# A change to a kernel

A Trainium2 kernel in Tile. Each change is traced through the code before it is run; then its result is given, and at the end why.

## The inputs

From the reference program:

~~~python
D_MODEL = 1024
BATCH = 1
SEQ = 512
DEPTH = 2
N_HEADS = 16
HEAD_DIM = D_MODEL // N_HEADS
N_KV_HEADS = 4
GROUP = N_HEADS // N_KV_HEADS
ROT_DIM = HEAD_DIM // 4
ROPE_THETA = 500000.0
WINDOW = 128
BLOCK = 128
CONV_WIDTH = D_MODEL
CONV_K = 3
D_FF = -(-8 * D_MODEL // (3 * 256)) * 256
Q_W = N_HEADS * HEAD_DIM
KV_W = N_KV_HEADS * HEAD_DIM
IN_COLS = Q_W + 2 * KV_W + 3 * CONV_WIDTH + 2 * D_MODEL
RMS_EPS = 1e-6
NEG_INF = -1e30
DEPTH_2 = 1
HEAD_DIM_2 = 64
N_MIXERS = 4
N_HEADS_TOTAL = D_MODEL // HEAD_DIM_2
HPM = N_HEADS_TOTAL // N_MIXERS
GW = HPM * HEAD_DIM_2
MIX_WIDTH = GW * N_MIXERS
DIFF_QK_DIM = HEAD_DIM_2 // 2
D_FF_2 = 2816
CONV_WIDTH_2 = 3
NUM_BUCKETS = 32
MAX_EXACT = NUM_BUCKETS // 2
MAX_DISTANCE = 128
N_BIAS_HEADS = 2 * HPM
Q_BLOCK = 128
CMP_LEN = 32
CMP_STRIDE = 16
SEL_LEN = 64
N_SEL = 16
WINDOW_2 = 512
FORCED_SCORE = 1.0e4
NEG = -1.0e30
EPS = 1e-6
P_IN = sum(SPLIT_SIZES)
_drawn_inputs = setup_inputs
def setup_inputs(seed=0):
    out = dict(first_inputs(seed))
    for name, value in second_inputs(seed + 1).items():
        if name != "x":
            out[name + "_2"] = value
    return out
def setup_inputs(seed=0):
    import zlib
    import numpy as np
    out = dict(_drawn_inputs(seed))
    spreads = {}
    factors = {'attn_sink': 8.0,
     'rel_bias_2': 4.963,
     'ada_b_2': 5.37,
     'norm_mix_g_2': 8.0,
     'norm_ffn_g_2': 8.0,
     'diff_qnorm_g_2': 8.0,
     'diff_knorm_g_2': 8.0,
     'diff_lambda_2': 29.287,
     'diff_subln_g_2': 51.162,
     'fox_qnorm_g_2': 8.0,
     'fox_knorm_g_2': 8.0,
     'fox_b_f_2': 47.147,
     'nsa_qnorm_g_2': 8.0,
     'nsa_knorm_g_2': 8.0,
     'nsa_pe_2': 3.017,
     'ffn_conv_b_2': 24.115}
    for name, (base, spread) in spreads.items():
        noise = np.random.default_rng([zlib.crc32(name.encode()), seed]).standard_normal(out[name].shape)
        drawn = base * np.exp(spread * noise) if base else spread * noise
        out[name] = __import__('jax').numpy.asarray(drawn.astype(out[name].dtype))
    for name, factor in factors.items():
        out[name] = (out[name] * factor).astype(out[name].dtype)
    return out
~~~

## The kernel

This version passes the check below. Parts that the changes do not touch are left out, as marked.

~~~python
import math
from contextlib import ExitStack
import numpy as np
import concourse.bass as bass
import concourse.tile as tile
from concourse import mybir
F32 = mybir.dt.float32
F32R = mybir.dt.float32r
AF = mybir.ActivationFunctionType
OP = mybir.AluOpType
P = 128
T = 512
D = 1024
NB = 8
DEPTH = 2
NH = 16
NKV = 4
HD = 64
# ... lines 19 to 24 left out
U = 1024
HV = ((0, 256), (256, 512))
# ... lines 27 to 50 left out
def fm_units(w):
    m = w.shape[1] // P
    return w.reshape(NB, P, m, P).transpose(2, 1, 0, 3).reshape(m, P, U)
def tm_units(w, per):
    c = w.shape[1]
    u = w.reshape(NB // per, per, P, c).transpose(0, 2, 1, 3).reshape(NB // per, P, per * c)
    if per * c < U:
        u = np.concatenate([u, np.zeros((u.shape[0], P, U - per * c), u.dtype)], axis=2)
    return u
# ... lines 60 to 62 left out
def pack(inp):
    units = []
    def put(u):
        units.append(u)
    for l in range(DEPTH):
# ... lines 68 to 73 left out
        put(np.stack([cc, cx, cb], axis=1).reshape(24, P, U))
# ... lines 75 to 78 left out
        put(np.stack([fm_units(inp["w_gate"][l]), fm_units(inp["w_up"][l])], axis=1).reshape(2 * NF, P, U))
        put(down_units(inp["w_down"][l]))
    w = inp["w_in_2"][0]
    o = np.cumsum([0, 256, 256, 256, 256, 256, 256, 4, 256, 256, 256, 256, 64, 64, 64, 64, 64, 64, 12])
    aq, ak, av, bq, bk, bv, bf, cq, ck, cv, dq, dkc, dvc, dks, dvs, dkw, dvw, dg = (
        w[:, o[i]:o[i + 1]] for i in range(18))
# ... lines 85 to 97 stand in the diff
    put(np.stack([fm_units(up[:, :FF]), fm_units(up[:, FF:])], axis=1).reshape(2 * NF, P, U))
    put(down_units(inp["ffn_w_down_2"][0]))
    lay, nc_ = col_layout()
    cols = np.zeros((P, nc_), np.float32)
# ... lines 102 to 136 left out
    consts2 = np.concatenate([tri, past], axis=1)
    i32 = np.eye(32, dtype=np.float32)
    z32 = np.zeros_like(i32)
    sel = np.zeros((P, 4, 352), np.float32)
# ... lines 141 to 155 left out
    ct, st = np.ones((HD, T), np.float32), np.zeros((HD, T), np.float32)
# ... lines 157 to 173 left out
class FM:
    def __init__(self, k, name, n, dt):
        self.k, self.name, self.n, self.dt = k, name, n, dt
        self.t = {}
    def __getitem__(self, i):
        j = i // 2
        if j not in self.t:
            self.t[j] = self.k.blk(f"{self.name}{j}", [P, 2, T], self.dt)
        return self.t[j][:, i % 2, :]
class Pair:
    def __init__(self, k, name, n):
        self.hi = FM(k, name + "h", n, F32R)
        self.lo = FM(k, name + "l", n, F32R)
# ... lines 187 to 189 left out
        self.w, self.ps = [], []
# ... lines 191 to 194 left out
            self.ps = [k.ps("hd") for _ in range(self.n)]
# ... lines 196 to 200 left out
class Stream:
# ... lines 202 to 205 left out
        self.raw = {}
        self.hl = {}
        self.loaded = 0
        self.cut = 0
        self.used = 0
# ... lines 211 to 213 left out
            t = self.k.rawp.tile([P, U], F32, name=f"raw{u}", tag="raw")
# ... lines 215 to 217 left out
    def cut_to(self, n):
        nc = self.k.nc
        while self.cut < min(n, self.nu):
            u = self.cut
            self.load_to(u + 1)
            raw = self.raw.pop(u)
            hi = self.k.blk(f"wh{u}", [P, U], F32R)
            lo = self.k.blk(f"wl{u}", [P, U], F32R)
            nc.scalar.copy(hi, raw)
            nc.vector.tensor_sub(lo, raw, hi.bitcast(F32))
            self.hl[u] = (hi, lo)
            self.cut += 1
            self.load_to(u + 1 + self.RAW)
# ... lines 231 to 235 left out
class Kern:
    def __init__(self, ctx, tc, a, out):
        self.tc, self.nc, self.a, self.out = tc, tc.nc, a, out
        self.cpool = ctx.enter_context(tc.tile_pool(name="cpool", bufs=1))
        self.blkp = ctx.enter_context(tc.tile_pool(name="blkp", bufs=self.NBLK))
        self.rawp = ctx.enter_context(tc.tile_pool(name="rawp", bufs=self.NRAW))
        self.tmpp = ctx.enter_context(tc.tile_pool(name="tmpp", bufs=self.NTMP))
        self.dramp = ctx.enter_context(tc.tile_pool(name="dramp", bufs=1, space=bass.MemoryType.DRAM))
        self.xhp = ctx.enter_context(tc.tile_pool(name="xhp", bufs=self.NXH))
        self.smp = ctx.enter_context(tc.tile_pool(name="smp", bufs=3))
        self.psp = ctx.enter_context(tc.tile_pool(name="psp", bufs=8, space=bass.MemoryType.PSUM))
# ... lines 247 to 249 left out
        self.st = Stream(self, a["w"])
    def n(self, s):
        self.uid += 1
        return f"{s}_{self.uid}"
    def blk(self, name, shape, dt):
        return self.blkp.tile(shape, dt, name=self.n(name), tag="blk")
    def tmp(self, name="tmp", dt=F32):
        return self.tmpp.tile([P, T], dt, name=self.n(name), tag="tmp")
    def half(self, name):
        return self.smp.tile([P, 256], F32, name=self.n(name), tag=name, bufs=self.HALF[name])
    HALF = {"tsq": 3, "csq": 2, "Rp": 2}
    NBLK, NTMP, NXH, NRAW = 39, 5, 5, 3
    def small(self, name, shape, dt=F32, bufs=3):
        return self.smp.tile(shape, dt, name=self.n(name), tag=name, bufs=bufs)
    TAIL = 4
    PS_TAG = {"pc": 1, "pb": 1}
    PS_BUFS = (7, 1)
    def ps(self, name="ps"):
        i = self.PS_TAG.get(name, 0)
        return self.psp.tile([P, T], F32, name=self.n(name), tag="ps%d" % i, bufs=self.PS_BUFS[i])
    def col(self, name, i):
        o, _ = self.lay[name]
        return self.cols[:, o + i:o + i + 1]
    def setup(self):
        nc = self.nc
        self.cols = self.cpool.tile([P, self.ncol], F32, name="cols")
        nc.sync.dma_start(self.cols, self.a["cols"])
# ... lines 277 to 288 left out
        self.caus = self.cst[:, 384:512]
# ... lines 290 to 295 left out
    def order(self, ins, prev):
# ... lines 297 to 311 left out
    def sigmoid_small(self, out, x, shape):
        nc = self.nc
        e = self.small("sg_e%d" % len(shape), shape, bufs=1)
        g = self.small("sg_g%d" % len(shape), shape, bufs=1)
        nc.vector.scalar_tensor_tensor(e, x, -1.0, x, op0=OP.mult, op1=OP.max)
        self.act(e, e, AF.Exp, scale=-1.0)
        nc.vector.tensor_scalar(g, x, 0.0, None, op0=OP.is_ge)
        nc.vector.tensor_tensor(g, g, e, op=OP.max)
        nc.vector.tensor_scalar(e, e, 1.0, None, op0=OP.add)
        nc.vector.reciprocal(e, e)
        nc.vector.tensor_mul(out, g, e)
# ... lines 323 to 326 left out
        self.act(r, s, AF.Exp, scale=-0.5)
# ... lines 328 to 334 left out
        pc = self.ps("pc")
# ... lines 336 to 351 left out
        pb = self.ps("pb")
# ... lines 353 to 364 left out
        nc.scalar.activation(hi, src, AF.Copy, scale=g)
        nc.vector.scalar_tensor_tensor(lo, src, g, hi.bitcast(F32), op0=OP.mult, op1=OP.subtract)
    def xload(self, hi, j):
        if (hi, j) in self.xpre:
            return self.xpre.pop((hi, j))
        t = self.xhp.tile([P, 2, 256], F32, name=self.n("xh"), tag="xh")
# ... lines 371 to 373 left out
        d = self.dramp.tile([P, 2, 256], F32, name=self.n("xd"))
# ... lines 375 to 421 left out
    def split(self, hi, lo, src):
        self.nc.scalar.copy(hi, src)
        self.nc.vector.tensor_sub(lo, src, hi.bitcast(F32))
    def mm_kb(self, ps, w, h, kb, first, last, wk=None, hv=(0, T)):
# ... lines 426 to 432 left out
    def mblock(self, h):
        w = self.st.next()
        ps = self.ps()
        for kb in range(NB):
            self.mm_kb(ps, w, h, kb, kb == 0, kb == NB - 1)
        return ps
# ... lines 439 to 443 left out
    def layer(self, l, tail, pend):
# ... lines 445 to 472 left out
        C, S = cs[:, 0, :], cs[:, 1, :]
# ... lines 474 to 481 left out
        KH, KL = FM(self, "KH", NKV, F32R), FM(self, "KL", NKV, F32R)
# ... lines 483 to 493 left out
        V = FM(self, "V", 4, F32R)
        for tb in range(4):
            src = pv[tb // 2][:, (tb % 2) * 256:(tb % 2) * 256 + 256].rearrange("p (g d) -> p g d", g=4)
            vv = V[tb].rearrange("p (g a d) -> p g a d", g=4, a=2)
# ... lines 498 to 501 left out
        Q = FM(self, "Q", NH, F32R)
        for m in range(NB):
            q = rope(head.ps[2] if m == 0 else self.mblock(h))
            for j in range(2):
                hd = 2 * m + j
# ... lines 507 to 516 left out
        def conv_cx(m):
# ... lines 518 to 523 left out
            nc.vector.scalar_tensor_tensor(c[:, 0:T - 1], u[:, 1:T], self.col(cw, 16 + m), c[:, 0:T - 1],
                                           op0=OP.mult, op1=OP.add)
            cur["c"] = c
        def conv_cb(m):
            t = self.tmp("cbR")
            nc.vector.tensor_mul(t, self.mblock(h), self.R)
            nc.gpsimd.tensor_mul(y[m], t, cur.pop("c"))
        bg = [lambda m=m, f=f: f(m) for m in range(NB) for f in (conv_cc, conv_cx, conv_cb)]
        o = FM(self, "o", NB, F32)
        self.band_attention(l, Q, KH, KL, V, o, bg)
        yp = Pair(self, "yp", NB)
        z = FM(self, "z", NB, F32)
        for m in range(NB):
            nc.vector.tensor_mul(z[m], self.mblock(h), self.R)
            self.split(yp.hi[m], yp.lo[m], y[m])
        op_ = Pair(self, "op", NB)
        for m in range(NB):
            self.act(z[m], z[m], AF.Sigmoid)
            nc.vector.tensor_mul(z[m], self.mblock(yp), z[m])
# ... lines 543 to 573 left out
    def post_evac(self, ps, acc, m, mg, g, t0, t1, sqs=None):
# ... lines 575 to 602 left out
        fg = FM(self, "fg", NB, F32)
# ... lines 604 to 607 left out
        box, sqs = [], ([], [])
# ... lines 609 to 629 left out
        ps = self.ps()
# ... lines 631 to 636 left out
    def band_attention(self, l, Q, KH, KL, V, o, bg):
        nc = self.nc
        PP, DEN, PT = {}, {}, {}
# ... lines 640 to 643 left out
        def pslice(h, i):
            a, b = PP[h]
            n = HI[i] - LO[i]
# ... lines 647 to 653 stand in the diff
                n = HI[i] - LO[i]
                ps = self.ps("s")
                q = Q[h][:, i * P:(i + 1) * P]
                nc.tensor.matmul(ps[:, :n], q, KH[g][:, LO[i]:HI[i]], start=True, stop=False)
                nc.tensor.matmul(ps[:, :n], q, KL[g][:, LO[i]:HI[i]], start=False, stop=True)
                b0 = P if i == 0 else 0
                nc.vector.tensor_tensor_reduce(out=pslice(h, i), in0=ps[:, :n], in1=self.band[:, b0:b0 + n],
                                               scale=0.125, scalar=sk, op0=OP.add, op1=OP.max,
# ... lines 662 to 675 left out
        def Tr(h):
            banks = [self.ps("pt") for _ in range(3)]
# ... lines 678 to 708 left out
        nst = NH + 2
        done = 0
# ... lines 711 to 739 left out
                ps = self.ps("tb")
# ... lines 741 to 744 left out
    def load_bias(self, h0):
        F = FM(self, "F", 4, F32)
        for h in range(4):
            a = self.bias_d[h0 + h]
            self.nc.sync.dma_start(F[h], bass.AP(tensor=a.tensor, offset=a.offset + 127, ap=[[639, P], [1, T]]))
        return F
# ... lines 751 to 753 left out
        o, _ = self.lay["c"]
# ... lines 755 to 779 left out
            ps = self.ps("ada")
# ... lines 781 to 788 left out
    def b2_consts(self):
# ... lines 790 to 792 left out
        for G, o, n in ((self.G1, 8, "nmg"), (self.G2, 32, "nfg")):
            c0 = self.lay[n][0]
            nc.vector.scalar_tensor_tensor(G, self.mod[:, o:o + NB], 1.0, self.cols[:, c0:c0 + NB], op0=OP.add,
                                           op1=OP.mult)
        self.gk = sm("gk", 5)
        for i, (q, k, j, sc) in enumerate((("dgq", "dgk", 0, 32 ** -0.5), ("fgq", "fgk", 0, 0.125),
                                           ("ngq", "ngk", 0, 0.125), ("ngq", "ngk", 1, 0.125),
                                           ("ngq", "ngk", 2, 0.125))):
# ... lines 801 to 807 left out
        lv = self.cols[:, o:o + P].rearrange("p (a b d) -> p a b d", a=2, b=2)
        nc.vector.tensor_mul(lm.rearrange("p (a d) -> p a d", a=2), lv[:, :, 0, :], lv[:, :, 1, :])
        ls = self.small("ls", [P, 2], bufs=1)
        nc.vector.reduce_sum(ls, lm.rearrange("p (a d) -> p a d", a=2), axis=mybir.AxisListType.X)
        self.act(ls, ls, AF.Exp)
        self.nlam = sm("nlam", 1)
        nc.vector.scalar_tensor_tensor(self.nlam, ls[:, 0:1], 0.8 - 0.6 * math.exp(-0.0), ls[:, 1:2], op0=OP.add,
                                       op1=OP.subtract)
        nc.vector.tensor_scalar(self.nlam, self.nlam, -1.0, None, op0=OP.mult)
        c2 = self.blk("consts2", [P, 384], F32)
        nc.sync.dma_start(c2, self.a["consts2"])
        self.tri, self.past = c2[:, 0:P], c2[:, P:384]
        self.sbm = self.blk("sbm", [P, 2 * P], F32R)
        t = self.tmp("sbraw")
        nc.sync.dma_start(t[:, :2 * P], self.a["sb"])
        nc.vector.tensor_copy(self.sbm, t[:, :2 * P])
    def chain2(self, i, pend, h, G, sh, xs=None, acc2=None, sq2=None):
        nc = self.nc
        t0, t1 = HV[i]
        sl = slice(t0, t1)
        if pend:
            acc, mg, sqs = pend
            pb = self.bcast(self.rstd(acc, HV[i], sqs[i]), 2)
# ... lines 831 to 842 left out
        pb = self.bcast(self.rstd(acc2, HV[i], sq2), 2)
        R = self.half("Rp")
        nc.scalar.copy(R, pb[:, :256])
        def post():
            for kb in range(NB):
# ... lines 848 to 851 left out
                self.split(h.hi[kb][:, sl], h.lo[kb][:, sl], t)
        return post
    def tm_group(self, h, cols, per, evac, tbs):
        nun = -(-NB // per)
        box = {}
        def go(tb0):
            nc = self.nc
            if not box:
                box["w"] = [self.st.next(ahead=0) for _ in range(nun)]
            self.st.cut_to(self.st.used + 1 + tb0 // 2)
            ws = box["w"]
            ps = self.ps("tm")
            for kb in range(NB):
                w = ws[kb // per]
                sl = slice((kb % per) * cols, (kb % per + 1) * cols)
                for i in range(tbs):
                    o = ps[:, i * cols:(i + 1) * cols]
                    tsl = slice((tb0 + i) * P, (tb0 + i + 1) * P)
                    nc.tensor.matmul(o, h.hi[kb][:, tsl], w[0][:, sl], start=kb == 0 and i == 0, stop=False)
# ... lines 871 to 908 stand in the diff
        for dst, own, oth in ((dst0, lo, hi), (dst1, hi, lo)):
            nc.scalar.copy(dst[own], ps[own])
            nc.vector.tensor_sub(dst[oth], ps[own], dst[own].bitcast(F32))
    def k_dup(self, ps, KH, KL, g, n=T):
# ... lines 913 to 938 stand in the diff
            n = (i + 1) * P
            N = max(n, 256)
            ps = self.ps("s")
            for j, (q, k) in enumerate(passes):
                nc.tensor.matmul(ps[:, :N], q[:, i * P:(i + 1) * P], k[:, :N], start=j == 0, stop=j == len(passes) - 1)
            nc.vector.tensor_tensor_reduce(out=sl[i], in0=ps[:, :n], in1=bias(i), scale=1.0, scalar=-3e38, op0=OP.add,
                                           op1=OP.max, accum_out=m[:, i:i + 1])
        nm = self.small("at_nm", [P, 4])
        nc.vector.tensor_scalar(nm, m, -1.0, None, op0=OP.mult)
        den = self.small("at_den", [P, 4])
        for i in range(4):
            self.act(sl[i], sl[i], AF.Exp, bias=nm[:, i:i + 1], accum_out=den[:, i:i + 1])
        r = self.small("at_r", [P, 4])
        nc.vector.reciprocal(r, den)
        return sl, r
# ... lines 954 to 956 left out
    def sm_trans(self, sl):
        nc = self.nc
        banks = [self.ps("pt") for _ in range(3)]
# ... lines 960 to 965 left out
        for b in range(3):
            t = self.blk("ptb", [P, 2, T], F32R)
            c0 = P if b else 0
# ... lines 969 to 979 left out
    def o_out(self, ps, dst, half):
# ... lines 981 to 984 left out
        nc.vector.tensor_add(dst[own], ps[0:64], ot[own])
    def block2(self, tail, pend, upto=None):
        nc = self.nc
        self.b2_consts()
        h = Pair(self, "h2", NB)
        head = Head(self, h, 4)
        acc2 = self.tmp("acc2")
        self.cross(tail, lambda i: self.chain2(i, pend, h, self.G1, 0, acc2=acc2), head, lambda i: None)
        o = FM(self, "o2", NB, F32)
        lo_h, hi_h = slice(0, 64), slice(64, 128)
        Qc, KHc, KLc = FM(self, "Qc", 4, F32R), FM(self, "KHc", 4, F32R), FM(self, "KLc", 4, F32R)
        for m in range(2):
            self.q_stack(head.ps[m], Qc[2 * m], Qc[2 * m + 1])
        for m in range(2):
            ps = head.ps[2 + m]
            for j in range(2):
                g = 2 * m + j
                own, oth = (lo_h, hi_h) if j == 0 else (hi_h, lo_h)
                nc.scalar.copy(KHc[g][own], ps[own])
                nc.scalar.copy(KHc[g][oth], ps[own])
# ... lines 1005 to 1031 stand in the diff
            else:
                self.k_dup(ps, hl[:, 0, :], hl[:, 1, :], self.gk[:, 0:1])
            for a in range(4):
                p2 = self.ps("sel")
                if fb < 2:
                    s0, s1 = zs[:, a * 160:a * 160 + P], zs[:, a * 160 + 32:a * 160 + 160]
                    dst = Q4[4 * fb + a]
                else:
                    s0, s1 = ys[:, a * 192:a * 192 + P], ys[:, a * 192 + 64:a * 192 + 192]
                    dst = K4[4 * (fb - 2) + a]
                nc.tensor.matmul(p2, s0, hl[:, 0, :], start=True, stop=False)
                nc.tensor.matmul(p2, s1, hl[:, 1, :], start=False, stop=True)
                if a % 2:
# ... lines 1045 to 1097 stand in the diff
            for j in range(4):
                xn[2 * j]
                nc.sync.dma_start(xn.t[j][:, :, HV[i][0]:HV[i][1]], self.xsrc[i][j])
        def evac(ps, m, t0, t1, sqs=None):
            xm = xn[m][:, t0:t1]
            nc.vector.scalar_tensor_tensor(xm, ps[:, t0:t1], self.mod[:, 16 + m:17 + m], xm, op0=OP.mult, op1=OP.add)
            if sqs is None:
                self.add_sq(acc[:, t0:t1], xm, m == 0, nc.gpsimd)
            else:
                self.tail_sq(xm, sqs)
# ... lines 1108 to 1123 left out
        xd = [self.dramp.tile([P, 2, T], F32, name=self.n("xf")) for _ in range(4)]
# ... lines 1125 to 1157 left out
    def sb_head(self, hd, Q, KH, KL, V, o):
        nc = self.nc
        box = {}
# ... lines 1161 to 1176 left out
        def S():
            banks = [self.ps("z") for _ in range(3)]
            scores(banks, True)
            ks = []
            for b in range(3):
                sl = slice(*rng[b])
                rz, ab = self.tmp("rz"), self.tmp("ab")
                nc.scalar.activation(ab[:, sl], banks[b][:, sl], AF.Abs, scale=0.125)
                nc.vector.tensor_scalar(rz[:, sl], banks[b][:, sl], 0.125, 0.0, op0=OP.mult, op1=OP.max)
                self.act(ab[:, sl], ab[:, sl], AF.Exp, scale=-1.0)
                self.act(ab[:, sl], ab[:, sl], AF.Ln, bias=1.0)
                nc.gpsimd.tensor_add(rz[:, sl], rz[:, sl], ab[:, sl])
                diag(rz, b)
                t = self.blk("sbk", [P, 2, T], F32R)
                self.split(t[:, 0, sl], t[:, 1, sl], rz[:, sl])
                ks.append(t)
            box["k"] = ks
        def C():
# ... lines 1195 to 1206 left out
            for b in range(3):
# ... lines 1208 to 1211 left out
                t = self.blk("sbt", [P, 2, T], F32R)
                self.split(t[:, 0, sl], t[:, 1, sl], e[:, sl])
                out.append(t)
            box["a"] = out
        def O():
# ... lines 1217 to 1228 stand in the diff
            nl = self.small("at_nl", [P, 4])
            nc.vector.tensor_scalar(nl, r1, self.nlam, None, op0=OP.mult)
            for i in range(4):
                nc.vector.scalar_tensor_tensor(s0[i], s1[i], nl[:, i:i + 1], s0[i], op0=OP.mult, op1=OP.add)
            box["p"] = s0
        def Tr():
            box["t"] = self.sm_trans(box.pop("p"))
        def O():
            ps = self.ps("o")
            self.pv(ps, lambda j: V[j][:, hd * P:(hd + 1) * P], box.pop("t"), True, True)
            if hd % 2 == 0:
                self.dtmp = self.blk("dsub", [P, 2, T], F32)
# ... lines 1241 to 1253 stand in the diff
        nc.scalar.activation(dst, p2, AF.Copy, scale=self.subg)
    def fox_cum(self, fg):
        nc = self.nc
        sm = lambda n: self.small(n, [P, 4, 4], bufs=1)
# ... lines 1258 to 1261 left out
        self.act(e, e, AF.Exp, scale=-1.0)
# ... lines 1263 to 1272 left out
        ps = self.ps("cum")
# ... lines 1274 to 1276 left out
        cum = self.small("cum", [P, 4, 4], bufs=1)
        cf = cum.rearrange("p a b -> p (a b)")
        pre = self.small("fx_pre", [P, 16], bufs=1)
        nc.vector.memset(pre[:, 0:4], 0.0)
        for i in range(1, 4):
# ... lines 1282 to 1301 stand in the diff
            box["t"] = self.sm_trans(box.pop("p"))
        def O():
# ... lines 1304 to 1310 stand in the diff
        src = bass.AP(tensor=kcvc.tensor, offset=kcvc.offset, ap=[list(kcvc.ap[0]), [1, 32], [16, 31]])
        o = self.lay["pe"][0]
        nc.vector.tensor_tensor(X, src, self.cols[:, o:o + 32][:, :, None].to_broadcast([P, 32, 31]), op=OP.add)
        ps = self.ps("cmp")
# ... lines 1315 to 1322 left out
        p2 = self.ps("cmpT")
        nc.tensor.transpose(p2[0:31, 0:P], kv[:, 0:31], self.ident)
        VCc = self.cpool.tile([32, P], F32R, name="VCc")
# ... lines 1326 to 1336 left out
        p3 = self.ps("cmpK")
        nc.tensor.transpose(p3[:, 0:31], kn[0:31, :], self.ident[0:31, 0:31])
        KCH = self.cpool.tile([P, 32], F32R, name="KCH")
        KCL = self.cpool.tile([P, 32], F32R, name="KCL")
        nc.vector.memset(KCH.bitcast(F32), 0.0)
# ... lines 1342 to 1354 stand in the diff
                    cmp_s()
            def Tr():
                box["t", br] = self.sm_trans(box.pop(("p", br)))
                if br == 1:
                    cmp_t()
            def O():
                if br == 0:
                    box["o"] = self.ps("o")
                ps = box["o"]
                self.pv(ps, lambda j: vsw[:, j, br * P:(br + 1) * P], box.pop(("t", br)), br == 0, False)
# ... lines 1365 to 1375 stand in the diff
                                     stop=i == 3 and a == 1)
            pc = self.small("pc", [P, 4, 32], bufs=2)
            nc.gpsimd.memset(pc, 0.0)
            m = self.small("at_m", [P, 4])
            cnt = [min(31, 8 * i + 7) for i in range(4)]
# ... lines 1381 to 1387 stand in the diff
            den = self.small("at_den", [P, 4])
            for i in range(4):
                p = pc[:, i, 0:cnt[i]]
# ... lines 1391 to 1397 stand in the diff
        def cmp_t():
            pc = box.pop("pc")
            ps = self.ps("ptc")
            for i in range(4):
                nc.tensor.transpose(ps[0:32, i * P:(i + 1) * P], pc[:, i, :], self.ident)
# ... lines 1403 to 1424 left out
~~~

## The check

Each version is built for the chip and then run in the instruction-level simulator with its race detector on. The run must end, and the outputs must be finite and agree with the reference within bounds. A version can fail by a data race, a semaphore race, a deadlock, NaN or inf, wrong values, a read of memory that it has not written, or a refusal by the build. The simulator fills memory that was never written with NaN and refuses most reads of bytes that still belong to an earlier tile. Tile gives a tile its slot at its first write; tiles of one tag take their slots in the order in which the code first writes them, while other ready work may be reordered; a deadlock over slots is found when the kernel is built.

## Change 1, to the kernel above

~~~diff
--- before.py
+++ after.py
@@ -85,13 +85,15 @@
     cat = lambda *t: np.concatenate(t, axis=1)
     put(fm_units(cat(cq, ck)))
     put(tm_units(cv, 4))
-    for t in (aq, ak, av, bq, bk, bv):
+    for t in (aq, ak, av):
         put(tm_units(t, 4))
-    put(fm_units(cat(dkc, dvc)))
     g = cat(dvs, dvw, bf, dg, dks, dkw)
     g = np.concatenate([g.reshape(NB, P, 272), np.zeros((1, P, 272), g.dtype)]).reshape(3, 3, P, 272)
     g = g.transpose(0, 2, 1, 3).reshape(3, P, 816)
     put(np.concatenate([g, np.zeros((3, P, U - 816), g.dtype)], axis=2))
+    for t in (bq, bk, bv):
+        put(tm_units(t, 4))
+    put(fm_units(cat(dkc, dvc)))
     put(tm_units(dq, 4))
     put(fm_units(inp["w_out_2"][0]))
     up = inp["ffn_w_up_2"][0]
@@ -647,7 +649,7 @@
             return (b if i == 3 else a)[:, OFF[i]:OFF[i] + n]
         def S(h):
             g = h // 4
-            PP[h] = (self.blk("pp", [P, U], F32), self.tmp("pp3"))
+            PP[h] = (self.blk("pp", [P, U], F32), self.xtile("pp3"))
             m = self.small("at_m", [P, 4])
             sk = self.cols[:, sink0 + h:sink0 + h + 1]
             for i in range(4):
@@ -871,38 +873,48 @@
                     nc.tensor.matmul(o, h.hi[kb][:, tsl], w[1][:, sl], start=False, stop=False)
                     nc.tensor.matmul(o, h.lo[kb][:, tsl], w[0][:, sl], start=False,
                                      stop=kb == NB - 1 and i == tbs - 1)
-            for i in range(tbs):
-                evac(tb0 + i, ps[:, i * cols:(i + 1) * cols])
+            evac(tb0, ps[:, :tbs * cols])
         return [lambda t=t: go(t) for t in range(0, 4, tbs)]
-    def v_evac(self, dst, src, n):
-        nc = self.nc
-        s = src.rearrange("p (g d) -> p g d", g=n)
-        vv = dst.rearrange("p (g a d) -> p g a d", g=n, a=2)
-        nc.scalar.copy(vv[:, :, 0, :], s)
-        nc.vector.tensor_sub(vv[:, :, 1, :], s, vv[:, :, 0, :].bitcast(F32))
-    def tm_norm(self, src, dst, ng, gsz, dup=1):
+    def v_evac(self, hi, lo, src):
+        self.nc.scalar.copy(hi, src)
+        self.nc.vector.tensor_sub(lo, src, hi.bitcast(F32))
+    def v_pair(self, V, n):
+        def evac(tb0, ps):
+            V[tb0]
+            vv = V.t[tb0 // 2][:, :, :n * P].rearrange("p t (g a d) -> p t g a d", g=n, a=2)
+            s = ps.rearrange("p (t g d) -> p t g d", t=2, g=n)
+            for i in range(2):
+                self.v_evac(vv[:, i, :, 0, :], vv[:, i, :, 1, :], s[:, i])
+        return evac
+    def tm_rstd(self, src, ng, gsz):
         nc = self.nc
         sq = self.tmp("tmsq")
         n = ng * gsz
         nc.scalar.activation(sq[:, :n], src, AF.Square)
         v = self.small("rs_v", [P, 24])[:, :ng]
-        r = self.small("tm_r", [P, 8])[:, :ng]
+        r = self.small("tm_r", [P, 16])[:, :ng]
         nc.vector.reduce_sum(v, sq[:, :n].rearrange("p (a b) -> p a b", a=ng), axis=mybir.AxisListType.X)
         nc.vector.tensor_scalar(v, v, 1.0 / gsz, EPS, op0=OP.mult, op1=OP.add)
         self.rstd_small(v, r, ng)
-        s = src.rearrange("p (a b) -> p a b", a=ng)
-        if dup == 1:
-            nc.vector.tensor_tensor(dst.rearrange("p (a b) -> p a b", a=ng), s,
-                                    r[:, :, None].to_broadcast([P, ng, gsz]), op=OP.mult)
-        else:
-            nc.vector.tensor_tensor(dst.rearrange("p (a c b) -> p a c b", a=ng, c=dup),
-                                    s[:, :, None, :].to_broadcast([P, ng, dup, gsz]),
-                                    r[:, :, None, None].to_broadcast([P, ng, dup, gsz]), op=OP.mult)
+        return r
+    def tm_norm(self, src, dst, ng, gsz):
+        r = self.tm_rstd(src, 2 * ng, gsz)
+        self.nc.vector.tensor_tensor(dst.rearrange("p t (a b) -> p t a b", a=ng),
+                                     src.rearrange("p (t a b) -> p t a b", t=2, a=ng),
+                                     r.rearrange("p (t a) -> p t a", t=2)[:, :, :, None].to_broadcast([P, 2, ng, gsz]),
+                                     op=OP.mult)
+    def xtile(self, name):
+        return self.xhp.tile([P, T], F32, name=self.n(name), tag="xh")
     def to_fm(self, tiles, c0):
         ps = self.ps("tofm")
         for tb in range(4):
             self.nc.tensor.transpose(ps[:, tb * P:(tb + 1) * P], tiles(tb)[:, c0:c0 + P], self.ident)
         return ps
+    def to_fm_dup(self, x, c0):
+        d = self.xtile("kdup")
+        self.nc.gpsimd.tensor_copy(d.rearrange("p (t c b) -> p t c b", t=4, c=2),
+                                   x[:, :, None, c0:c0 + HD].to_broadcast([P, 4, 2, HD]))
+        return self.to_fm(lambda tb: d[:, tb * P:(tb + 1) * P], 0)
     def q_stack(self, ps, dst0, dst1):
         nc = self.nc
         lo, hi = slice(0, 64), slice(64, 128)
@@ -913,26 +925,35 @@
         nc = self.nc
         nc.scalar.activation(KH, ps, AF.Copy, scale=g)
         nc.vector.scalar_tensor_tensor(KL, ps, g, KH.bitcast(F32), op0=OP.mult, op1=OP.subtract)
-    def pipeline(self, insts, bg, order):
-        done, n = 0, len(insts)
-        depth = max(d for d in order if d is not None) + 1
-        nst = n + depth - 1
-        slots = sum(1 for d in order if d is None)
-        for s in range(nst):
-            k = 0
-            for d in order:
-                if d is None:
-                    k += 1
-                    want = (len(bg) * (s * slots + k)) // (nst * slots)
-                    while done < want:
-                        bg[done]()
-                        done += 1
-                elif 0 <= s - d < n and d < len(insts[s - d]):
-                    insts[s - d][d]()
+    def pipeline(self, groups):
+        insts = [(g, f) for g, (fs, _) in enumerate(groups) for f in fs]
+        first = [sum(len(fs) for fs, _ in groups[:g]) for g in range(len(groups))]
+        done = [0] * len(groups)
+        n = len(insts)
+        def bg(s, part):
+            g = insts[min(s, n - 1)][0]
+            items = groups[g][1]
+            steps = 2 * len(groups[g][0]) - 1
+            k = 2 * (s - first[g]) + part + 1
+            want = len(items) if s >= n else min(len(items), -(-len(items) * k // steps))
+            while done[g] < want:
+                items[done[g]]()
+                done[g] += 1
+        def stage(i, d):
+            if 0 <= i < n and d in insts[i][1]:
+                insts[i][1][d]()
+        stage(0, "P")
+        for s in range(n + 2):
+            stage(s, "S")
+            stage(s + 1, "P")
+            bg(s, 0)
+            stage(s - 1, "T")
+            bg(s, 1)
+            stage(s - 2, "O")
     PO = [0, 128, 0, 384]
     def sm_scores(self, passes, bias):
         nc = self.nc
-        a, b = self.blk("pp", [P, U], F32), self.tmp("pp3")
+        a, b = self.blk("pp", [P, U], F32), self.xtile("pp3")
         sl = [(b if i == 2 else a)[:, self.PO[i]:self.PO[i] + (i + 1) * P] for i in range(4)]
         m = self.small("at_m", [P, 4])
         for i in range(4):
@@ -1005,27 +1026,49 @@
                 nc.vector.tensor_sub(KLc[g][own], ps[own], KHc[g][own].bitcast(F32))
                 nc.vector.tensor_sub(KLc[g][oth], ps[own], KHc[g][own].bitcast(F32))
         Vc = FM(self, "Vc", 4, F32R)
-        for f in self.tm_group(h, 256, 4, lambda tb, ps: self.v_evac(Vc[tb], ps, 4), 2):
+        for f in self.tm_group(h, 256, 4, self.v_pair(Vc, 4), 2):
             f()
         xa = [self.blk("xa", [P, 2, T], F32) for _ in range(2)]
-        xav = lambda tb: xa[tb // 2][:, tb % 2, :]
         Va = FM(self, "Va", 4, F32R)
-        bg = (self.tm_group(h, 256, 4, lambda tb, ps: self.tm_norm(ps, xav(tb)[:, 0:256], 8, 32), 2)
-              + self.tm_group(h, 256, 4, lambda tb, ps: self.tm_norm(ps, xav(tb)[:, 256:512], 8, 32), 2)
-              + self.tm_group(h, 256, 4, lambda tb, ps: self.v_evac(Va[tb], ps, 4), 2))
-        self.pipeline([self.sb_head(hd, Qc[hd], KHc[hd], KLc[hd], Vc, o) for hd in range(4)], bg, [2, 1, None, 0, None])
-        F = self.load_bias(0)
-        zs = self.blk("zs", [P, 4 * 160], F32R)
-        ys = self.blk("ys", [P, 4 * 192], F32R)
-        for a in range(2):
-            t = self.blk("selraw", [P, 704], F32)
-            nc.sync.dma_start(t, self.a["sel"][:, a * 704:(a + 1) * 704])
-            for b in range(2):
-                nc.scalar.copy(zs[:, (2 * a + b) * 160:(2 * a + b + 1) * 160], t[:, b * 352:b * 352 + 160])
-                nc.vector.tensor_copy(ys[:, (2 * a + b) * 192:(2 * a + b + 1) * 192], t[:, b * 352 + 160:(b + 1) * 352])
+        vsw = self.blk("vsw", [P, 4, 256], F32R)
+        xd = self.blk("xd", [P, 4, 256], F32)
+        fg = self.small("fg", [P, 4, 16], bufs=1)
+        kcvc = self.blk("kcvc", [P, T], F32)
+        ksw = self.blk("ksw", [P, 4, P], F32)
         Q4, K4 = FM(self, "Q4", 8, F32R), FM(self, "K4", 8, F32R)
-        for fb in range(4):
-            ps = self.to_fm(xav, fb * P)
+        xbq = self.blk("xbq", [P, 4, 256], F32)
+        xbk = self.blk("xbk", [P, 4, 256], F32)
+        Vb = FM(self, "Vb", 4, F32R)
+        Qb, KHb, KLb = FM(self, "Qb", 4, F32R), FM(self, "KHb", 4, F32R), FM(self, "KLb", 4, F32R)
+        Qd = FM(self, "Qd", 4, F32R)
+        KH, KL = FM(self, "KHd", 2, F32R), FM(self, "KLd", 2, F32R)
+        op_ = Pair(self, "op2", NB)
+        F = {}
+        box = {}
+        def sw_evac(tb, ps):
+            vv = vsw[:, tb, :].rearrange("p (g a d) -> p g a d", g=2, a=2)
+            self.v_evac(vv[:, :, 0, :], vv[:, :, 1, :], ps[:, 0:128].rearrange("p (g d) -> p g d", g=2))
+            nc.scalar.copy(fg[:, tb, :], ps[:, 128:144])
+            nc.vector.tensor_copy(ksw[:, tb, :], ps[:, 144:272])
+        def ksw_norm():
+            r = self.tm_rstd(ksw.rearrange("p t b -> p (t b)"), 8, 64).rearrange("p (t a) -> p t a", t=4)
+            nc.gpsimd.tensor_tensor(ksw.rearrange("p t (a b) -> p t a b", a=2),
+                                    ksw.rearrange("p t (a b) -> p t a b", a=2),
+                                    r[:, :, :, None].to_broadcast([P, 4, 2, 64]), op=OP.mult)
+        def diff_prep():
+            F["a"] = self.load_bias(0)
+            box["zs"] = self.blk("zs", [P, 4 * 160], F32R)
+            box["ys"] = self.blk("ys", [P, 4 * 192], F32R)
+            for a in range(2):
+                t = self.blk("selraw", [P, 704], F32)
+                nc.sync.dma_start(t, self.a["sel"][:, a * 704:(a + 1) * 704])
+                for b in range(2):
+                    nc.scalar.copy(box["zs"][:, (2 * a + b) * 160:(2 * a + b + 1) * 160], t[:, b * 352:b * 352 + 160])
+                    nc.vector.tensor_copy(box["ys"][:, (2 * a + b) * 192:(2 * a + b + 1) * 192],
+                                          t[:, b * 352 + 160:(b + 1) * 352])
+        def diff_fm(fb):
+            zs, ys = box["zs"], box["ys"]
+            ps = self.to_fm(lambda tb: xa[tb // 2][:, tb % 2, :], fb * P)
             hl = self.blk("dhl", [P, 2, T], F32R)
             if fb < 2:
                 self.split(hl[:, 0, :], hl[:, 1, :], ps)
@@ -1045,53 +1088,50 @@
                     nc.vector.tensor_copy(dst, p2)
                 else:
                     nc.scalar.copy(dst, p2)
-        xb = [self.blk("xb", [P, 768], F32) for _ in range(4)]
-        Vb = FM(self, "Vb", 4, F32R)
-        bg = (self.tm_group(h, 256, 4, lambda tb, ps: self.tm_norm(ps, xb[tb][:, 0:256], 4, 64), 2)
-              + self.tm_group(h, 256, 4, lambda tb, ps: self.tm_norm(ps, xb[tb][:, 256:768], 4, 64, dup=2), 2)
-              + self.tm_group(h, 256, 4, lambda tb, ps: self.v_evac(Vb[tb], ps, 4), 2))
-        self.pipeline([self.diff_head(hd, Q4, K4, Va, F, o) for hd in range(4)], bg, [0, None, 1, None, 2])
-        Q4 = K4 = F = None
-        kcvc = self.tmp("kcvc")
-        def kcvc_bg():
-            nc.scalar.copy(kcvc, self.mblock(h))
-        kcvc_bg()
-        vsw = self.blk("vsw", [P, 4, 256], F32R)
-        xd = [self.blk("xd", [P, 2, T], F32) for _ in range(2)]
-        xdv = lambda tb: xd[tb // 2][:, tb % 2, :]
-        fg = self.small("fg", [P, 4, 16], bufs=1)
-        def sw_evac(tb, ps):
-            self.v_evac(vsw[:, tb, :], ps[:, 0:128], 2)
-            nc.scalar.copy(fg[:, tb, :], ps[:, 128:144])
-            self.tm_norm(ps[:, 144:272], xdv(tb)[:, 256:512], 2, 64, dup=2)
-        for f in self.tm_group(h, 272, 3, sw_evac, 1):
-            f()
-        cum = self.fox_cum(fg)
-        Qb, KHb, KLb = FM(self, "Qb", 4, F32R), FM(self, "KHb", 4, F32R), FM(self, "KLb", 4, F32R)
-        for fb in range(2):
-            self.q_stack(self.to_fm(lambda tb: xb[tb], fb * P), Qb[2 * fb], Qb[2 * fb + 1])
-        for g in range(4):
-            self.k_dup(self.to_fm(lambda tb: xb[tb], 256 + g * P), KHb[g], KLb[g], self.gk[:, 1:2])
-        bg = self.tm_group(h, 256, 4, lambda tb, ps: self.tm_norm(ps, xdv(tb)[:, 0:256], 4, 64), 2)
-        self.pipeline([self.fox_head(hd, Qb[hd], KHb[hd], KLb[hd], Vb, cum, o) for hd in range(4)], bg,
-                      [0, None, 1, None, 2])
-        KCH, KCL, VCc = self.compress(kcvc)
-        gates = self.small("gates", [P, 4, 16], bufs=1)
-        self.sigmoid_small(gates, fg, [P, 4, 16])
-        Qd = FM(self, "Qd", 4, F32R)
-        KH, KL = FM(self, "KHd", 2, F32R), FM(self, "KLd", 2, F32R)
-        for fb in range(2):
-            self.q_stack(self.to_fm(xdv, fb * P), Qd[2 * fb], Qd[2 * fb + 1])
-        for g in range(2):
-            self.k_dup(self.to_fm(xdv, 256 + g * P), KH[g], KL[g], self.gk[:, 3 + g:4 + g])
-        F = self.load_bias(4)
+        def fox_q(fb):
+            self.q_stack(self.to_fm(lambda tb: xbq[:, tb, :], fb * P), Qb[2 * fb], Qb[2 * fb + 1])
+        def fox_k(g):
+            self.k_dup(self.to_fm_dup(xbk, g * HD), KHb[g], KLb[g], self.gk[:, 1:2])
+        def nsa_q(fb):
+            self.q_stack(self.to_fm(lambda tb: xd[:, tb, :], fb * P), Qd[2 * fb], Qd[2 * fb + 1])
+        def nsa_k(g):
+            self.k_dup(self.to_fm_dup(ksw, g * HD), KH[g], KL[g],
+                       self.gk[:, 3 + g:4 + g])
+        def fox_pre():
+            box["cum"] = self.fox_cum(fg)
+        def nsa_gates():
+            box["gates"] = self.small("gates", [P, 4, 16], bufs=1)
+            self.sigmoid_small(box["gates"], fg, [P, 4, 16])
+        def nsa_cmp():
+            box["cmp"] = self.compress(kcvc)
+            F["d"] = self.load_bias(4)
+        def osplit(m):
+            self.split(op_.hi[m], op_.lo[m], o[m])
+        P1 = lambda f, *a: (lambda: f(*a))
+        bg_sb = (self.tm_group(h, 256, 4, lambda tb, ps: self.tm_norm(ps, xa[tb // 2][:, :, 0:256], 8, 32), 2)
+                 + self.tm_group(h, 256, 4, lambda tb, ps: self.tm_norm(ps, xa[tb // 2][:, :, 256:512], 8, 32), 2)
+                 + self.tm_group(h, 256, 4, self.v_pair(Va, 4), 2)
+                 + [diff_prep] + [P1(diff_fm, 0), P1(diff_fm, 2)])
+        bg_diff = (self.tm_group(h, 272, 3, sw_evac, 1)
+                   + [ksw_norm, fox_pre, P1(diff_fm, 1), P1(diff_fm, 3)]
+                   + self.tm_group(h, 256, 4, lambda tb, ps: self.tm_norm(ps, xbq[:, tb:tb + 2, :], 4, 64), 2)
+                   + self.tm_group(h, 256, 4, lambda tb, ps: self.tm_norm(ps, xbk[:, tb:tb + 2, :], 4, 64), 2)
+                   + [P1(fox_q, 0)] + [P1(fox_k, g) for g in range(2)]
+                   + self.tm_group(h, 256, 4, self.v_pair(Vb, 4), 2))
+        bg_fox = ([P1(fox_q, 1)] + [P1(fox_k, g) for g in range(2, 4)]
+                  + [lambda: nc.scalar.copy(kcvc, self.mblock(h)), nsa_gates]
+                  + self.tm_group(h, 256, 4, lambda tb, ps: self.tm_norm(ps, xd[:, tb:tb + 2, :], 4, 64), 2)
+                  + [nsa_cmp] + [P1(nsa_k, g) for g in range(2)] + [P1(nsa_q, fb) for fb in range(2)])
+        bg_nsa = [P1(osplit, m) for m in range(6)]
         insts = []
         for hd in range(4):
-            insts += self.nsa_head(hd, Qd[hd], KH, KL, KCH, KCL, vsw, VCc, F, gates, o)
-        self.pipeline(insts, [], [0, 1, 2])
-        op_ = Pair(self, "op2", NB)
-        for m in range(NB):
-            self.split(op_.hi[m], op_.lo[m], o[m])
+            insts += self.nsa_head(hd, Qd, KH, KL, box, vsw, F, o)
+        self.pipeline([([self.sb_head(hd, Qc[hd], KHc[hd], KLc[hd], Vc, o) for hd in range(4)], bg_sb),
+                       ([self.diff_head(hd, Q4, K4, Va, F, o) for hd in range(4)], bg_diff),
+                       ([self.fox_head(hd, Qb, KHb, KLb, Vb, box, o) for hd in range(4)], bg_fox),
+                       (insts, bg_nsa)])
+        for m in range(6, NB):
+            osplit(m)
         acc = self.tmp("acc")
         xn = FM(self, "xn", NB, F32)
         for i in range(2):
@@ -1217,12 +1257,12 @@
             ps = self.ps("o")
             self.pv(ps, lambda j: V[j][:, hd * P:(hd + 1) * P], box.pop("a"), True, True)
             self.o_out(ps, o[4 + hd // 2], hd % 2)
-        return [S, C, O]
+        return {"S": S, "T": C, "O": O}
     def diff_head(self, hd, Q4, K4, V, F, o):
         nc = self.nc
         box = {}
         def S():
-            bias = lambda i: F[hd][:, (3 - i) * P:T]
+            bias = lambda i: F["a"][hd][:, (3 - i) * P:T]
             s0, r0 = self.sm_scores([(Q4[2 * hd], K4[2 * hd])], bias)
             self.sm_scale(s0, r0)
             s1, r1 = self.sm_scores([(Q4[2 * hd + 1], K4[2 * hd + 1])], bias)
@@ -1241,13 +1281,13 @@
             self.o_out(ps, self.dtmp[:, 0, :], hd % 2)
             if hd % 2:
                 self.diff_sub(self.dtmp, o[hd // 2])
-        return [S, Tr, O]
+        return {"S": S, "T": Tr, "O": O}
     def diff_sub(self, t, dst):
         nc = self.nc
         ps = self.ps("dsub")
         for tb in range(4):
             nc.tensor.transpose(ps[:, tb * P:(tb + 1) * P], t[:, 0, tb * P:(tb + 1) * P], self.ident)
-        self.tm_norm(ps, t[:, 1, :], 8, 64)
+        self.tm_norm(ps, t[:, 1, :].rearrange("p (t b) -> p t b", t=2), 4, 64)
         p2 = self.ps("dsub2")
         for tb in range(4):
             nc.tensor.transpose(p2[:, tb * P:(tb + 1) * P], t[:, 1, tb * P:(tb + 1) * P], self.ident)
@@ -1282,20 +1322,22 @@
             nc.vector.tensor_add(pre[:, 4 * i:4 * i + 4], pre[:, 4 * i - 4:4 * i], ps[:, 16 + 4 * i - 4:16 + 4 * i])
         nc.vector.tensor_add(cf, ps[:, 0:16], pre)
         return cum
-    def fox_head(self, hd, Q, KH, KL, V, cum, o):
+    def fox_head(self, hd, Q, KH, KL, V, env, o):
         nc = self.nc
         box = {}
-        def S():
+        def Pre():
+            cum = env["cum"]
             pb = self.bcast(cum[:, :, hd])
             nck = self.tmp("nck")
             nc.scalar.activation(nck, pb, AF.Copy, scale=-1.0)
-            def bias(i):
-                n = (i + 1) * P
-                t = self.tmp("fb")
-                nc.vector.tensor_scalar(t[:, :n], nck[:, :n], cum[:, i, hd:hd + 1], None, op0=OP.add)
-                nc.gpsimd.tensor_add(t[:, n - P:n], t[:, n - P:n], self.caus)
-                return t[:, :n]
-            s, r = self.sm_scores([(Q, KH), (Q, KL)], bias)
+            a, b = self.blk("fb", [P, U], F32), self.xtile("fb3")
+            box["b"] = [(b if i == 2 else a)[:, self.PO[i]:self.PO[i] + (i + 1) * P] for i in range(4)]
+            for i, t in enumerate(box["b"]):
+                nc.gpsimd.tensor_scalar(t, nck[:, :(i + 1) * P], cum[:, i, hd:hd + 1], 0.0, op0=OP.add, op1=OP.add)
+                nc.gpsimd.tensor_add(t[:, i * P:], t[:, i * P:], self.caus)
+        def S():
+            b = box.pop("b")
+            s, r = self.sm_scores([(Q[hd], KH[hd]), (Q[hd], KL[hd])], lambda i: b[i])
             self.sm_scale(s, r)
             box["p"] = s
         def Tr():
@@ -1304,7 +1346,7 @@
             ps = self.ps("o")
             self.pv(ps, lambda j: V[j][:, hd * P:(hd + 1) * P], box.pop("t"), True, True)
             self.o_out(ps, o[2 + hd // 2], hd % 2)
-        return [S, Tr, O]
+        return {"P": Pre, "S": S, "T": Tr, "O": O}
     def compress(self, kcvc):
         nc = self.nc
         X = self.blk("cmpx", [P, 32, 31], F32)
@@ -1342,13 +1384,14 @@
         nc.vector.memset(KCL.bitcast(F32), 0.0)
         self.k_dup(p3[:, 0:31], KCH[:, 0:31], KCL[:, 0:31], self.gk[:, 2:3])
         return KCH, KCL, VCc
-    def nsa_head(self, hd, Q, KH, KL, KCH, KCL, vsw, VCc, F, gates, o):
+    def nsa_head(self, hd, Qd, KH, KL, env, vsw, F, o):
         nc = self.nc
         box = {}
         def mk(br):
             def S():
-                s, r = self.sm_scores([(Q, KH[br]), (Q, KL[br])], lambda i: F[hd][:, (3 - i) * P:T])
-                nc.vector.tensor_mul(r, r, gates[:, :, 4 + 4 * (br + 1) + hd])
+                Q = Qd[hd]
+                s, r = self.sm_scores([(Q, KH[br]), (Q, KL[br])], lambda i: F["d"][hd][:, (3 - i) * P:T])
+                nc.vector.tensor_mul(r, r, env["gates"][:, :, 4 + 4 * (br + 1) + hd])
                 self.sm_scale(s, r)
                 box["p", br] = s
                 if br == 1:
@@ -1365,11 +1408,13 @@
                 if br == 1:
                     t = box.pop("tc")
                     for a in range(2):
-                        nc.tensor.matmul(ps, VCc, t[0:32, a, :], start=False, stop=a == 1)
+                        nc.tensor.matmul(ps, env["cmp"][2], t[0:32, a, :], start=False, stop=a == 1)
                     self.o_out(box.pop("o"), o[6 + hd // 2], hd % 2)
-            return [S, Tr, O]
+            return {"S": S, "T": Tr, "O": O}
         def cmp_s():
             ps = self.ps("sc")
+            KCH, KCL, _ = env["cmp"]
+            Q = Qd[hd]
             for i in range(4):
                 for a, K in enumerate((KCH, KCL)):
                     nc.tensor.matmul(ps[:, i * 32:(i + 1) * 32], Q[:, i * P:(i + 1) * P], K, start=i == 0 and a == 0,
@@ -1381,7 +1426,7 @@
             for i in range(4):
                 j0 = 384 - P * i + 31
                 nc.vector.tensor_tensor_reduce(out=pc[:, i, 0:cnt[i]], in0=ps[:, i * 32:i * 32 + cnt[i]],
-                                               in1=F[hd][:, j0:j0 + 16 * (cnt[i] - 1) + 1:16], scale=1.0,
+                                               in1=F["d"][hd][:, j0:j0 + 16 * (cnt[i] - 1) + 1:16], scale=1.0,
                                                scalar=-3e38, op0=OP.add, op1=OP.max, accum_out=m[:, i:i + 1])
             nm = self.small("at_nm", [P, 4])
             nc.vector.tensor_scalar(nm, m, -1.0, None, op0=OP.mult)
@@ -1391,7 +1436,7 @@
                 self.act(p, p, AF.Exp, bias=nm[:, i:i + 1], accum_out=den[:, i:i + 1])
             r = self.small("at_r", [P, 4])
             nc.vector.reciprocal(r, den)
-            nc.vector.tensor_mul(r, r, gates[:, :, 4 + hd])
+            nc.vector.tensor_mul(r, r, env["gates"][:, :, 4 + hd])
             nc.vector.tensor_tensor(pc, pc, r[:, :, None].to_broadcast([P, 4, 32]), op=OP.mult)
             nc.vector.tensor_mul(pc[:, 0, 0:7], pc[:, 0, 0:7], self.valid[:, 0:7])
             box["pc"] = pc
~~~

### Trace

1. The hunks, in order.
- `pack`: unit order becomes cq/ck, cv, aq, ak, av, g (3 units), bq, bk, bv, dkc/dvc, dq.
- `band_attention`, `sm_scores`: `pp3` moves from tag `tmp` to tag `xh` (5 slots, [P,512] fp32).
- `tm_group`: one `evac` per PSUM tile. New `v_pair`, `tm_rstd`, two-block `tm_norm`, `xtile`, `to_fm_dup` (GpSimd copy into `xh`). `tm_r` grows to [P,16].
- `pipeline`: one loop over 20 instances, stages P/S/T/O, a background list per group.
- `block2`: preparation becomes `bg_sb`, `bg_diff`, `bg_fox`, `bg_nsa`. `kcvc`, `ksw`, `xbq`, `xbk`, `xd` take tag `blk` (39 slots).
- Heads return dicts. `fox_head` builds its bias in `Pre` on GpSimd (`fb` in `blk`, `fb3` in `xh`). NSA reads `env` and `F["d"]`.

2. Does the stream hand out units in packed order? Consumers in code order: aq, ak, av (`bg_sb`); g, bq, bk, bv (`bg_diff`); `mblock(h)` for `kcvc`, then dq (`bg_fox`). This equals the packed order.

3. Is every name written before its first read? Instances: sb 0-3, diff 4-7, fox 8-11, nsa 12-19. For four-instance groups `want = ceil(len*k/7)`.
- `bg_sb`, 9 items: k=1..7 gives 2, 3, 4, 6, 7, 8, 9. `diff_prep` runs at s=2 part 0, `diff_fm(0)` at s=2 part 1, `diff_fm(2)` at s=3 part 0. S(4) and S(5) need `Q4[0..3]`, `K4[0..3]` and `F["a"]`, all present.
- `bg_diff`, 17 items: 3, 5, 8, 10, 13, 15, 17. `diff_fm(1)` and `(3)` are items 7 and 8, done at s=5, before S(6). `fox_pre` is item 6, before P(8) at s=7. `Qb[0..1]`, `KHb[0..1]` and `Vb` are finished at s=7.
- `bg_fox`, 12 items: 2, 4, 6, 7, 9, 11, 12. `fox_k(3)` is done at s=8. All NSA inputs exist at s=11, ahead of S(12).
- `bg_nsa`, 6 items over 15 steps: `o[0]` at s=12, `o[1]` at 13, `o[2]` at 14, `o[3]` at 15. The last writer of `o[3]` is O(11) at s=13.
No reader precedes its writer.

4. Shapes and engines. `tm_norm(ps, …, 8, 32)`: `ps` is 512 wide, `tm_rstd` gets ng=16, n=512, and 16 fits `rs_v` (24) and `tm_r` (16). With (4, 64): 8×64=512. `diff_sub` views 512 as t=2, a=4, b=64, the same eight groups as before. `sw_evac` gets `ps[:, :272]` with tbs=1. `ksw_norm` has 8 groups of 64 over 512. The new GpSimd instructions touch `xbk`, `ksw`, `d`, `r`, `nck`, `cum`, `caus`, `fb`, `fb3`, all in SBUF. The Trainium skill, "PSUM — Partial Sum Buffer", bars GpSimd from PSUM, and PSUM is read only by the ScalarE and VectorE lines. `tm_r` adds 96 bytes; the other pools keep their sizes.

5. Tag `xh`, 5 slots. Fox step: `pp3` of s-1, `pp3` of s, `fb3` of s+1, one `kdup`: 4. Diff S: previous s0, new s0, s1: 3. The printed use fits. What `self.xpre` holds during `band_attention` is decided in lines left out.

6. Tag `blk`, 39 slots, at s=2. Weights: the last av call has tb0=2, so `cut_to(self.st.used + 1 + tb0 // 2)` cuts two units ahead, `wh` and `wl` each, 4 slots held for the g group at s=4. This reads `used` as units handed out; `next` is left out.
At `diff_fm(0)`, after T(1): `h` 8, second tiles of `Qc`/`KHc`/`KLc` 3, `Vc` 2, `consts2` and `sbm` 2, `xa` 2, `Va` 2, `F` 2, `zs`/`ys` 2, weights 4: 27. Add `sbk`(2), `sbt`(0), `sbt`(1): 36. Add `dhl` and two `Q4` tiles: 39, exactly full. `dhl` is then released, O(0) releases three `sbt` and takes one `o` tile: 36.

7. Tag `blk` at s=3. The code order is `stage(3,"S")`, `bg(3,0)`, `stage(2,"T")`, `bg(3,1)`, `stage(1,"O")`. Held after S(3):
- `h` 8, `o` tile 2: 9
- `Qc`, `KHc`, `KLc` second tiles (head 3): 12
- `Vc` 2: 14
- `consts2`, `sbm`: 16
- `xa` 2 (read by `diff_fm(1)`, `(3)` at s=5), `Va` 2: 20
- `F["a"]` 2, `zs`, `ys`: 24
- `Q4` 2: 26
- weights ahead 4: 30
- `sbt`(1) 3, `sbk`(2) 3, `sbk`(3) 3: 39.
The readers of `tri`, `past` and `sbm` are left out; the count takes them as still pending. The second tiles of `Qc`/`KHc`/`KLc` are counted on the same footing, since `C`'s body is left out.
`diff_fm(2)` now asks `hl = self.blk("dhl", …)`, the 40th tile, followed by two `K4` tiles.

8. Can reordered work free a slot? `sbt`(1) is freed by `self.pv(ps, …, box.pop("a"))` in O(1), into `ps = self.ps("o")`, tag `ps0`. That tile is first written after the four `p2 = self.ps("sel")` tiles, also `ps0`. Their first write is `nc.tensor.matmul(p2, s0, hl[:, 0, :], …)`, which needs `dhl`. So O(1) waits on `dhl`.
`sbk`(2) is freed by `C`. `S` passes on only `box["k"]`, float32r hi/lo pairs, and the lines of `C` that take PSUM are left out. Any `ps0` tile there also follows `sel`. Every other holder in step 7 has a reader in T, O or at s≥4.
The chain closes: `dhl` waits for a slot, the slots wait for O(1) and T(2), and those wait in `ps0` order behind matmuls that read `dhl`.

9. How much slack does the count have? If `C` does not read Q and K, three slots return after S(3): 36, then `dhl` and two `K4` tiles make 39, and the knot moves on. The next place, s=5 part 0: `h` 8, `o` 1, `consts2` 1, `xa` 2, `Va` 2, `F` 2, `zs`/`ys` 2, `vsw`/`ksw` 2, weights ahead 4, `Q4`/`K4` up to 6 once the first tiles are released, `pp` 2, `sbt`(3) 3, `dhl` 1: 36. That fits, so s=3 is the deciding point. The flag in `scores(banks, True)` shows a second mode of the same helper, which points to a second call but does not print it.

10. Ordering. No manual semaphores are added or removed; Tile orders the moved accesses, GpSimd's successive writes of `t` in `Pre` included, through its dependency tracking.

11. Weighing. Stream order, producers, shapes and engine legality close on printed lines. The open finding is the `blk` count of 40 against 39 at `diff_fm(2)`, with its releases locked behind the `ps0` write order. It arises in scheduling, ahead of any simulated fault, and holds on every schedule if the count stands. The margin is one slot and rests partly on readers left out. The forecast is a slot deadlock found at the build.

Verdict before the run: it deadlocks (chance of passing: 17 in 100).

### Result

The version deadlocked.

~~~text
DeadlockException: Deadlock detected!
Tile pc_2940_18021 (needed by I-18022, InstMemset from kernel.py::1423) is waiting for a slot of tag 'pc' of pool 'smp' (bufs=2); all of that tag's slots are held by pc_2852_17673, pc_2897_17848.
Tile raw301_15842 (needed by I-15843, InstDMACopy from kernel.py::217) is waiting for a slot of tag 'raw' of pool 'rawp' (bufs=3); all of that tag's slots are held by raw298_15258, raw299_15377, raw300_15437.
Tile dhl_2441_15697 (needed by I-15698, InstActivation from kernel.py::926) is waiting for a slot of tag 'blk' of pool 'blkp' (bufs=39); all of that tag's slots are held by F0_2402_15538, F1_2403_15541, KHc1_2304_14824, KLc1_2305_14827, Q40_2420_15617, Q41_2423_15626, Qc1_2301_14809, Va0_2385_15428, Va1_2389_15488, Vc0_2307_14883, Vc1_2311_14943, consts2_2193_14144, h2h0_2234_14399, h2h1_2238_14411, h2h2_2242_14423, h2h3_2246_14435, h2l0_2235_14400, h2l1_2239_14412, h2l2_2243_14424, h2l3_2247_14436, o22_2426_15643, sbk_2395_15512, sbk_2398_15523, sbk_2401_15535, sbk_2433_15666, sbk_2436_15677, [cut]
If the tiles on a line above must be live at the same time, raise bufs= for their tag or give some of them another tag.
  line 1465, in kernel: with tile.TileContext(nc, schedule_with_timeline_sim=True) as tc, ExitStack() as ctx:
~~~

## Trying a fix

Steps 7 and 8 found it: `dhl_2441` is the 40th `blk` tile of 39 (the holder list is cut). A repair can release slots before more are requested. The same slip threatens at s=4, where two `pp`, `vsw`, `ksw` and three g units meet.

~~~diff
--- before.py
+++ after.py
@@ -861,5 +861,5 @@
             if not box:
                 box["w"] = [self.st.next(ahead=0) for _ in range(nun)]
-            self.st.cut_to(self.st.used + 1 + tb0 // 2)
+            self.st.cut_to(self.st.used + tb0 // 2)
             ws = box["w"]
             ps = self.ps("tm")
@@ -945,10 +945,10 @@
         stage(0, "P")
         for s in range(n + 2):
+            stage(s - 2, "O")
+            stage(s - 1, "T")
+            bg(s, 0)
             stage(s, "S")
             stage(s + 1, "P")
-            bg(s, 0)
-            stage(s - 1, "T")
             bg(s, 1)
-            stage(s - 2, "O")
     PO = [0, 128, 0, 384]
     def sm_scores(self, passes, bias):
@@ -1113,6 +1113,7 @@
                  + self.tm_group(h, 256, 4, self.v_pair(Va, 4), 2)
                  + [diff_prep] + [P1(diff_fm, 0), P1(diff_fm, 2)])
-        bg_diff = (self.tm_group(h, 272, 3, sw_evac, 1)
-                   + [ksw_norm, fox_pre, P1(diff_fm, 1), P1(diff_fm, 3)]
+        bg_diff = ([P1(diff_fm, 1), P1(diff_fm, 3)]
+                   + self.tm_group(h, 272, 3, sw_evac, 1)
+                   + [ksw_norm, fox_pre]
                    + self.tm_group(h, 256, 4, lambda tb, ps: self.tm_norm(ps, xbq[:, tb:tb + 2, :], 4, 64), 2)
                    + self.tm_group(h, 256, 4, lambda tb, ps: self.tm_norm(ps, xbk[:, tb:tb + 2, :], 4, 64), 2)
~~~

O(1) and T(2) now precede `diff_fm(2)`, so `sbt`(1) and `sbk`(2) leave first. With one unit less cut ahead, about 36 `blk` tiles stand after S(3). At s=4, `xa`, `zs` and `ys` go before the g group, and the count stays near 37. Producers still precede readers. Left-out lines of `C`, `o_out` and `next` remain the risk, with a later tag deadlock as the likeliest second fault. Chance of passing: 77 in 100.

The patched version passed the check.

The run confirms that the build now orders the whole kernel and that the outputs agree; it was not run on a chip. It does not confirm the counts of 36 and 37, which rest on left-out `next` and `C`. The patch cures the fault by putting the stages that release slots ahead of the waiting tile and by lowering the live count. In the order of change 1 only one `pp` tile of S(4) is left when `bg(4, 0)` starts, not the two that the try names, because `s1` is read for the last time inside S(4). It gives up S(s) being issued before T(s-1), and one weight unit of cut-ahead in each `tm_group` call. None of its three hunks was tested alone.

## Why change 1 failed

The message sets the rule: a `blk` tile gets a slot only when fewer than 39 are held. Work that frees slots must not stand behind the waiting tile. The link through `ps0` is likely, since the message does not name it. The earlier kernel made `F`, `zs`/`ys`, `Q4` and `dhl` only after the `sb_head` pipeline, which ran its O stage first.

On a chip. The build stops while the instructions are being ordered, so no program exists and nothing reaches a chip.

The trace in hindsight. Steps 7 and 8 decided it, and their finding holds.

Step 9 is false where its list ends "`dhl` 1: 36": it omits `Vc` (2 tiles, read by O(3) at the end of s=5), and `Q4`/`K4` peak at 4 there rather than "up to 6". `F` counts 1 there, not 2, because S(5) was the last reader of its first tile. The sum is then 35 at most, which still fits. It also names s=5 as "The next place" and passes over s=4, where the `pp` tile that S(4) leaves behind meets `sbt`(2), `sbk`(3) and the g units of `bg(4, 0)`.

Steps 6 and 7 rested on left-out lines (`next`, `C`, readers of `tri`, `past`, `sbm`). The message shows `Qc1`, `KHc1`, `KLc1` and `consts2` held, which closes step 9's doubt about the three second tiles. Step 8's claim on `C`'s PSUM stays a guess. The patched version does not need that claim settled: O(1) and T(2) now come before `diff_fm(2)` in code order.

To carry over. When preparation work moves into a software pipeline's background list, count the live tiles of each shared tag at the step where it lands. If the count exceeds `bufs`, check whether the stage that frees slots must first write a tile, of the same tag or of another, that stands behind the waiting work.
